# Hybrid block: recurrent, state-space and differential-attention branches, then gated feed-forward

A Trainium2 kernel in Tile, and a series of changes to it. Each change is traced through the code, then its result is given.

The kernel computes one block for 512 latent and 256 context tokens of width 1024: a modulated norm, three branches that are gated and summed into `zacc`, an output projection, and a convolved gated feed-forward. `split` turns an operand into a `hi` and a `lo` float32r tile, so that a product of split operands is three matmuls accumulated in one PSUM bank. The phases are Python generators; `run` issues steps of a main generator and spreads the steps of a fill generator between them, and whatever fill is left is drained by `for _ in fill: pass`. PSUM is divided into two `pl0` and two `pl1` banks and four more that serve either as `ps` tiles or as two double-bank `sc` tiles. SBUF tiles share slots by tag (`t2` has 13, `t3` nine, `y` four), and all semaphores are derived from the order in which the code reads and writes the tiles.

## The kernel

This version passes the check below. Parts that the changes do not touch are left out, as marked.

~~~python
import math
from contextlib import ExitStack
import numpy as np
import concourse.bass as bass
import concourse.tile as tile
from concourse import mybir
from concourse.masks import make_identity
F32 = mybir.dt.float32
F32R = mybir.dt.float32r
I32 = mybir.dt.int32
AF = mybir.ActivationFunctionType
ALU = mybir.AluOpType
AX = mybir.AxisListType
PSUM = bass.MemoryType.PSUM
P = 128
D = 1024
NK = D // P
T = 512
TC = 256
NT = T + TC
FF = 2816
NF = FF // P
EPS = 1e-6
NEG = -1.0e30
LAM_INIT = 0.8 - 0.6 * math.exp(0.0)
C_QM, C_KM, C_VM, C_OM, C_GM = 0, 512, 1024, 1536, 2048
C_AQ, C_AK, C_AV, C_Z, C_X = 2064, 2576, 3088, 3600, 4112
C_B, C_C, C_DT, C_G = 4624, 4880, 5136, 5152
R_BM, R_MCW, R_MCB, R_SCW, R_SCB = 0, 48, 72, 80, 104
R3_MN, R3_SN, R3_SUB, R3_G = 4, 8, 12, 16
def build(tc, a, out):
    nc = tc.nc
    V, S, G, PE = nc.vector, nc.scalar, nc.gpsimd, nc.tensor
    es = ExitStack()
    def pool(name, bufs, space=None):
        kw = {"space": space} if space is not None else {}
        return tc.tile_pool(name=name, bufs=bufs, **kw)
    cst = es.enter_context(pool("cst", 1))
    wp = es.enter_context(pool("wp", 2))
    pl_pool = es.enter_context(pool("pl", 1, PSUM))
    ps_pool = []
    def open_ps(nps, nsc):
        if ps_pool:
            ps_pool.pop().close()
        st = ExitStack()
        ps_pool.append(st)
        st.tl = st.enter_context(pool("ps", nps, PSUM)) if nps else None
        st.sc = st.enter_context(pool("sc", nsc, PSUM)) if nsc else None
    open_ps(4, 0)
    lane = [None]
    turn = [0]
    NBK = (2, 2)
    def psl():
        w = lane[0]
        if w is None:
            turn[0] = (turn[0] + 1) % 4
            w = (0, 1, 0, 1)[turn[0]]
        return pl_pool.tile([P, 512], F32, tag="pl%d" % w, name="pl%d" % w, bufs=NBK[w])
    def pss():
        if ps_pool[0].tl is None:
            return psl()
        return ps_pool[0].tl.tile([P, 512], F32, tag="ps", name="psx")
    def mm(o, l, r, start=True, stop=True):
        return PE.matmul(o, l, r, start=start, stop=stop)
    def tt(eng, o, x, y, op):
        eng.tensor_tensor(out=o, in0=x, in1=y, op=op)
    def stt(o, x, sc, y, op0, op1):
        V.scalar_tensor_tensor(out=o, in0=x, scalar=sc, in1=y, op0=op0, op1=op1)
    def ts(eng, o, x, s1, s2=None, op0=ALU.mult, op1=ALU.add):
        if s2 is None:
            eng.tensor_scalar(out=o, in0=x, scalar1=s1, scalar2=None, op0=op0)
        else:
            eng.tensor_scalar(out=o, in0=x, scalar1=s1, scalar2=s2, op0=op0, op1=op1)
    def act(o, x, f, bias=None, scale=None, accum=None):
        kw = {}
        if bias is not None:
            kw["bias"] = bias
        if scale is not None:
            kw["scale"] = scale
        if accum is not None:
            kw["accum_out"] = accum
        return S.activation(o, x, f, **kw)
    mrow = cst.tile([P, 256], F32, name="mrow")
    ident = cst.tile([P, P], F32, name="ident")
    make_identity(nc, ident)
    identr = cst.tile([P, P], F32R, name="identr")
    V.tensor_copy(identr, ident)
    I2 = cst.tile([P, 64], F32R, name="I2")
    tt(V, I2, ident[:, 0:64], ident[:, 64:128], ALU.add)
    masks = cst.tile([P, 2, P], F32, name="masks")
    G.memset(masks, 0.0)
    G.affine_select(out=masks[:, 0, :], in_=masks[:, 0, :], compare_op=ALU.is_ge, fill=NEG, base=0,
                    pattern=[[1, P]], channel_multiplier=-1)
    G.affine_select(out=masks[:, 1, :], in_=masks[:, 1, :], compare_op=ALU.is_ge, fill=NEG, base=0,
                    pattern=[[-1, P]], channel_multiplier=1)
    rsn = [0]
    def rstd(o, ssq, n, inv):
        rsn[0] += 1
        tg = "rs%d" % (rsn[0] % 3)
        x = cst.tile([P, 80], F32, tag=tg, name=tg, bufs=1)
        x, t = x[:, 0:n], x[:, 40:40 + n]
        ts(V, x, ssq, inv, EPS, ALU.mult, ALU.add)
        ts(V, o.bitcast(I32), x.bitcast(I32), -0.5, 1597463007.0, ALU.mult, ALU.add)
        ts(V, x, x, -0.5)
        for _ in range(3):
            tt(V, t, x, o, ALU.mult)
            tt(V, t, t, o, ALU.mult)
            stt(o, t, 1.5, o, ALU.add, ALU.mult)
    MT = cst.tile([P, 4, NK, 2], F32, name="MT")
    A1 = cst.tile([P, NK, 2], F32, name="A1")
    A2 = cst.tile([P, NK], F32, name="A2")
    scl = cst.tile([P, NK, 32], F32, name="scl")
    PT = cst.tile([P, 3, P], F32, name="PT")
    ssq2 = cst.tile([P, 4, 4], F32, name="ssq2")
    rsq2 = cst.tile([P, 4], F32, name="rsq2")
    lamcol = cst.tile([P, 4], F32, name="lamcol")
    subcol = cst.tile([P, 1], F32, name="subcol")
    gcol = cst.tile([P, 8], F32, name="gcol")
    NG = cst.tile([P, 16], F32, name="NG")
    def run(main, n_main=1, fill=(), n_fill=0, hp=0, lanes=False):
        main, fill = iter(main), iter(fill)
        done = i = 0
        while True:
            lane[0] = 1 if lanes else None
            with tc.high_priority(hp) if hp else ExitStack():
                end = next(main, "end") == "end"
            if end:
                break
            lane[0] = 0 if lanes else None
            i += 1
            while done < n_fill * i / n_main:
                if next(fill, "end") == "end":
                    done = n_fill
                    break
                done += 1
        for _ in fill:
            pass
        lane[0] = None
    sp = [0]
    def split(hi, lo, src):
        S.copy(hi, src)
        sp[0] += 1
        tt(G if sp[0] % 3 == 0 else V, lo, src, hi.bitcast(F32), ALU.subtract)
    def wpiece(w, k0, nk, c0, nc_):
        r = wp.tile([P, 1024], F32, tag="wr", name="wr", bufs=2).rearrange("p (k c) -> p k c", c=nc_)
        lo = wp.tile([P, 1024], F32R, tag="wl", name="wl", bufs=4).rearrange("p (k c) -> p k c", c=nc_)
        nc.sync.dma_start(r, w.rearrange("(k p) c -> p k c", p=P)[:, k0:k0 + nk, c0:c0 + nc_])
        hi = wp.tile([P, 1024], F32R, tag="wh", name="wh", bufs=4).rearrange("p (k c) -> p k c", c=nc_)
        split(hi, lo, r)
        return hi, lo
    w_in = a["w_in"][0]
    def wcol(c0):
        return wpiece(w_in, 0, NK, c0, P)
    def wblk(w, c0):
        return [wpiece(w, 0, 4, c0, 256), wpiece(w, 4, 4, c0, 256)]
    def proj_part(w, pl, pc, ks):
        hi, lo = w
        for k in ks:
            for n, (wt, v) in enumerate(((hi, 0), (hi, 1), (lo, 0))):
                st, sp_ = k == 0 and n == 0, k == NK - 1 and n == 2
                if pl is not None:
                    mm(pl, wt[:, k, :], hlat[v][:, k, :], st, sp_)
                if pc is not None:
                    mm(pc[:, 0:TC], wt[:, k, :], hctx[v][:, k, :], st, sp_)
    def proj_cm(w, lat=True, ctxt=False):
        pl = psl() if lat else None
        pc = psl() if ctxt else None
        proj_part(w, pl, pc, range(NK))
        return pl, pc
    pre = {}
    def proj_w(c0, lat=True, ctxt=False):
        return pre.pop(c0) if c0 in pre else proj_cm(wcol(c0), lat, ctxt)
    NS, NE, HP1, EX = 2, 3, 0, 3
    W = D // NS
    KW, QW = W // P, W // 256
    xp = es.enter_context(pool("xp", 1))
    hp = es.enter_context(pool("hp", 1))
    hlat = [hp.tile([P, NK, T], F32R, tag="hl%d" % v, name="hl%d" % v) for v in range(2)]
    hct = hp.tile([P, 2, NK, TC], F32R, tag="hc", name="hct")
    hctx = [hct[:, v] for v in range(2)]
    last = [None, None]
    def mod_cols(s, slot, m):
        tp = pss()
        for c in range(2):
            PE.transpose(out=tp[:, c * P:(c + 1) * P], in_=m[:, c * P:(c + 1) * P], identity=ident)
        for c in range(2):
            tt(V, MT[:, slot].rearrange("p (q c) r -> p q c r", c=2)[:, :, c, :],
               tp[:, c * P:(c + 1) * P].rearrange("p (q r) -> p q r", r=32)[:, :, 0:2],
               PT[:, 0, s * 8:s * 8 + 8].rearrange("p (q c) -> p q c", c=2)[:, :, c:c + 1].broadcast_to([P, 4, 2]), ALU.add)
    def mod_bc(s, bm, m, dst, mul=1.0):
        G.memset(bm, 0.0)
        for q in range(4):
            nc.sync.dma_start(bm[32 * q:32 * q + 1, :], a["b_mod"][0:1, s * D + q * 256:s * D + (q + 1) * 256])
        tt(V, m, m, bm, ALU.add)
        for q in range(4):
            ps = pss()
            mm(ps[:, 0:256], ident[:, 32 * q:32 * q + 1].broadcast_to([P, P]), m)
            act(dst[:, q * 256:(q + 1) * 256], ps[:, 0:256], AF.Copy, scale=mul)
    wgs = ExitStack()
    wgp = wgs.enter_context(pool("wgp", 1))
    with pool("ph0", 1) as p0:
        crow = p0.tile([32, P], F32, name="crow")
        nc.sync.dma_start(crow[0:8, :], a["c"][0].rearrange("(r c) -> r c", c=P))
        nc.sync.dma_start(crow[8:16, :], a["c_ctx"].rearrange("(r c) -> r c", c=P))
        wv = w_in.rearrange("(k p) c -> p k c", p=P)
        wgr = wgp.tile([P, NK, 32], F32, name="wgr")
        nc.sync.dma_start(wgr[:, :, 0:16], wv[:, :, C_GM:C_GM + 16])
        nc.sync.dma_start(wgr[:, :, 16:32], wv[:, :, C_DT:C_DT + 16])
        xs = p0.tile([P, 6, D], F32, name="xs")
        for i in range(3):
            src = a["ctx"][0] if i == 0 else a["x"][0, (i - 1) * 256:i * 256]
            nc.sync.dma_start(xs[:, 2 * i:2 * i + 2, :], src.rearrange("(j p) c -> p j c", p=P))
            if i == 0:
                nc.sync.dma_start(crow[16:24, :], a["norm1_g"][0].rearrange("(r c) -> r c", c=P))
                nc.sync.dma_start(crow[24:32, :], a["norm2_g"][0].rearrange("(r c) -> r c", c=P))
        V.memset(scl, 0.0)
        tp = pss()
        PE.transpose(out=tp[:, 0:32], in_=crow, identity=ident[0:32, 0:32])
        act(scl[:, :, 0:2], tp[:, 0:16].rearrange("p (r k) -> p k r", r=2), AF.Silu)
        V.tensor_copy(NG, tp[:, 16:32])
        ssq = p0.tile([P, 6], F32, name="ssq")
        rs = p0.tile([P, 6], F32, name="rs")
        xT = p0.tile([P, NK, NT], F32, name="xT")
        for i in range(3):
            for t in (2 * i, 2 * i + 1):
                junk = p0.tile([P, D], mybir.dt.bfloat16, tag="junk", name="junk", bufs=1)
# ... lines 227 to 230 left out
            for k in range(0, NK, 2):
                tp = pss()
                for n in range(4):
                    PE.transpose(out=tp[:, n * P:(n + 1) * P], in_=xs[:, 2 * i + n % 2, (k + n // 2) * P:(k + n // 2 + 1) * P],
                                 identity=ident)
                o = xT[:, k:k + 2, i * 256:(i + 1) * 256]
                if k % 4:
                    V.tensor_copy(o, tp.rearrange("p (k c) -> p k c", k=2))
                else:
                    S.copy(o, tp.rearrange("p (k c) -> p k c", k=2))
        wg = wgp.tile([P, NK, P], F32, name="wg")
        wgh = wgp.tile([P, NK, P], F32R, name="wgh")
        wgl = wgp.tile([P, NK, P], F32R, name="wgl")
        V.memset(wg, 0.0)
        prm = p0.tile([P, 3, P], F32, name="prm")
        V.memset(prm[:, 2, :], 0.0)
        V.memset(prm[96:128, 0, :], 0.0)
        def prow(which, r0, src):
            G.dma_start(prm[r0:r0 + src.shape[0], which, :], src)
        def rows(name):
            x = a[name][0]
            if len(x.shape) == 1:
                return x.rearrange("(r c) -> r c", c=P)
            return x.rearrange("k (r c) -> (k r) c", c=P)
        def grow(r, off, src):
            G.dma_start(prm[r:r + 1, 2, :].rearrange("o (d x) -> o d x", x=32)[:, off // 32:off // 32 + 2,
                                                                               off % 32:off % 32 + src.shape[2]], src)
# ... lines 258 to 273 left out
        def pt(w):
            tp = pss()
            PE.transpose(out=tp[:, 0:P], in_=prm[:, w, :], identity=ident)
            V.tensor_copy(PT[:, w, :], tp[:, 0:P])
# ... lines 278 to 282 left out
        def h_part(n):
            ps = pss() if n else psl()
            for k in range(NK):
                r = p0.tile([P, 2, W], F32, tag="wm", name="wm", bufs=20 // QW // 2)
# ... lines 287 to 294 left out
            R = 64 * QW
            m = p0.tile([P, 256], F32, tag="xw", name="msb", bufs=3)
# ... lines 297 to 346 left out
    def proj_tm(w, t):
        pl = psl()
        h_, t0 = (hctx, t) if t < 2 else (hlat, t - 2)
        tsl = slice(t0 * P, (t0 + 1) * P)
        for k in range(NK):
            hi, lo = w[k // 4]
            for n, (wt, v) in enumerate(((hi, 0), (lo, 0), (hi, 1))):
                mm(pl[:, 0:256], h_[v][:, k, tsl], wt[:, k % 4, :], k == 0 and n == 0, k == NK - 1 and n == 2)
        return pl[:, 0:256]
    def conv3(o, u, n, w0, w1, w2, b=None):
        if b is None:
            act(o, u, AF.Copy, scale=w1) if not hasattr(w1, "shape") else act(o, u, AF.Identity, scale=w1)
        else:
            act(o, u, AF.Identity, scale=w1, bias=b)
        stt(o[:, 1:n], u[:, 0:n - 1], w0, o[:, 1:n], ALU.mult, ALU.add)
        stt(o[:, 0:n - 1], u[:, 1:n], w2, o[:, 0:n - 1], ALU.mult, ALU.add)
    def pcol(which, r):
        return PT[:, which, r:r + 1]
# ... lines 365 to 372 left out
    def zx(name):
        return xp.tile([P, T], F32, tag="zx", name=name, bufs=8)
    zacc = [zx("zacc") for _ in range(NK)]
    def t2(dt=F32):
        return up.tile([P, 512], dt, tag="t2", name="t2", bufs=13)
    def t3(dt=F32):
        return up.tile([P, 780], dt, tag="t3", name="t3", bufs=9)
    def c4(dt=F32):
        return up.tile([P, 1040], dt, tag="c4", name="c4", bufs=2)
    def xw():
        return up.tile([P, 256], F32, tag="xw", name="xw", bufs=3)
    def ybuf():
        return yp.tile([P, 1024], F32R, tag="y", name="y", bufs=4)
    def ytile():
        y_ = ybuf()
        return y_[:, 0:T], y_[:, T:2 * T]
    def junk(n):
        return up.tile([P, 256], mybir.dt.bfloat16, tag="jk", name="jk", bufs=2)[:, 0:n]
    def sm(n):
        return up.tile([P, 40], F32, tag="sm", name="sm", bufs=9)[:, 0:n]
    def v3(x, c, n=None):
        return (x if n is None else x[:, 0:n]).rearrange("p (j c) -> p j c", c=c)
    def to_cm(y, col):
        tp = pss()
        for j in range(4):
            PE.transpose(out=tp[:, j * P:(j + 1) * P], in_=y[:, j, :], identity=ident)
        hi, lo = ytile()
        act(hi, tp, AF.Identity, scale=col)
        stt(lo, tp, col, hi.bitcast(F32), ALU.mult, ALU.subtract)
        return hi, lo
    def conv_b(o, u, n, wrow, brow, ci):
        conv3(o, u, n, pcol(0, wrow + ci), pcol(0, wrow + 8 + ci), pcol(0, wrow + 16 + ci), pcol(0, brow + ci))
    TA = t3()[:, 0:NT].rearrange("p (t c) -> p t c", c=P)
    TB = v3(t2(), P)
    DEC = t2()[:, 0:384].rearrange("p (a b) -> p a b", b=6)
    NM2 = t2(F32R)
    dbc = up.tile([P, 8], F32, name="dbc")
    G.dma_start(dbc, a["s_d"].broadcast_to([P, 8]))
    def lam_prep():
        lp = xw().rearrange("p (j f) -> p j f", f=64)
        G.dma_start(lp, a["a_lambda"].rearrange("o j f -> o (j f)").broadcast_to([P, 256]).rearrange("p (j f) -> p j f", f=64))
        lv = lp.rearrange("p (i j) f -> p i j f", j=2)
        lq = up.tile([P, P], F32, tag="kw", name="lq", bufs=4).rearrange("p (i f) -> p i f", f=64)
        tt(V, lq, lv[:, :, 0, :], lv[:, :, 1, :], ALU.mult)
        V.tensor_reduce(out=lamcol[:, 0:2], in_=lq, op=ALU.add, axis=AX.X)
        act(lamcol[:, 0:2], lamcol[:, 0:2], AF.Exp)
        tt(V, lamcol[:, 2:3], lamcol[:, 1:2], lamcol[:, 0:1], ALU.subtract)
        ts(V, lamcol[:, 2:3], lamcol[:, 2:3], -LAM_INIT, None, ALU.add)
    def gate_rows():
        H = slice(64, 128)
        L_ = slice(0, 64)
        I_ = t3()[0:64, 0:NT]
        X = t3()[:, 0:NT]
# ... lines 426 to 429 left out
        E = t3()[:, 0:NT]
# ... lines 431 to 433 left out
        U = t3()[:, 0:NT]
        ts(V, U[H], E[H], 1.0, None, ALU.add)
        LN = t3()[:, 0:NT]
# ... lines 437 to 443 left out
        L = t3()[0:64, 0:NT]
# ... lines 445 to 447 left out
        LD = t3()[0:64, 0:NT]
# ... lines 449 to 456 left out
        F = t3()[0:64, 0:NT]
        M = t3()[0:64, 0:NT]
        def scan(o, d0, d1, init, op0, op1):
            V.tensor_tensor_scan(out=o, data0=d0, data1=d1, initial=init, op0=op0, op1=op1)
# ... lines 461 to 467 left out
        def t6(x):
            return x.rearrange("p (t c) -> p t c", c=P)
# ... lines 470 to 476 left out
        NM = t3()[0:64, 0:NT]
# ... lines 478 to 503 left out
        on = up.tile([P, P], F32, tag="kw", name="on", bufs=4)[0:64]
# ... lines 505 to 519 left out
    KSC = 128.0 ** -0.5
    SEQ_T = ((0, 1, 2, 3, 4), (1, 0, 5, 4, 3))
    SEG = ((0, TC), (TC, NT))
    def conv_all(o, pl, pc, wrow, brow, ci):
        conv_b(o[:, 0:TC], pc[:, 0:TC], TC, wrow, brow, ci)
        conv_b(o[:, TC:NT], pl, T, wrow, brow, ci)
    def m_proj(hq, st):
        st["q"], st["k"], st["v"] = [], [], []
        def vals():
            for _ in range(2 - len(st["v"])):
                v = v3(t3(), 130)
                G.memset(v[:, :, 128:130], 1.0)
                st["v"].append(v)
        if hq == 0:
            vals()
        for hh in range(2):
            h = 2 * hq + hh
            pl, _ = proj_w(C_QM + h * P)
            q = t2()
            conv_b(q, pl, T, R_MCW, R_MCB, h)
            st["q"].append(q)
            yield
            pl, pc = proj_w(C_KM + h * P, True, True)
            k = t3()[:, 0:NT]
            conv_all(k, pl, pc, R_MCW, R_MCB, 4 + h)
            st["k"].append(k)
            yield
        if hq:
            for x in st["q"] + st["k"]:
                act(x, x, AF.Silu)
        w = wblk(w_in, C_VM + hq * 256)
        vals()
        for t in range(6):
            pt = proj_tm(w, t)
            for hh in range(2):
                S.copy(st["v"][hh][:, t, 0:P], pt[:, hh * P:(hh + 1) * P])
            if t % 2:
                yield
    def m_core(hq, st, ys):
        hb = [v3(t2(), P) for _ in range(2)]
        sq = sm(8)
        for hh in range(2):
# ... lines 562 to 571 left out
            for i in range(5):
                for d in range(2):
                    t = SEQ_T[d][i]
                    kw = up.tile([P, P], F32, tag="kw", name="kw", bufs=4)
# ... lines 576 to 636 left out
    def s_proj(g, st):
        xT_ = []
        for ct in range(2):
            pl, pc = proj_cm(wcol(C_X + g * 256 + ct * P), True, True)
            x = t3()[:, 0:NT]
            conv_all(x, pl, pc, R_SCW, R_SCB, g * 2 + ct)
            xT_.append(x)
            yield
        pl, pc = proj_cm(wcol(C_B + g * P), True, True)
        BT = st["B"] = t3()[:, 0:NT]
        conv_all(BT, pl, pc, R_SCW, R_SCB, 4 + g)
        yield
        pl, _ = proj_cm(wcol(C_C + g * P))
        CT = st["C"] = t2()
        conv_b(CT, pl, T, R_SCW, R_SCB, 6 + g)
        for x in xT_ + [BT, CT]:
            act(x, x, AF.Silu)
        yield
        st["x"] = []
        st["Bk"] = v3(t3(), P, 768)
        for x in xT_ + [BT]:
            dst = st["Bk"] if x is BT else v3(t3(), P, 768)
            if x is not BT:
                st["x"].append(dst)
            for t0, n in ((0, 4), (4, 2)):
                tp = psl()
                for t in range(n):
                    PE.transpose(out=tp[:, t * P:(t + 1) * P], in_=x[:, (t0 + t) * P:(t0 + t + 1) * P], identity=ident)
                S.copy(dst[:, t0:t0 + n, :], v3(tp, P, n * P))
        yield
    def s_core(g, st, ys):
# ... lines 668 to 717 left out
        for j in range(4):
# ... lines 719 to 731 left out
            for ct in range(2):
                cs = slice(ct * P, (ct + 1) * P)
                xd = up.tile([P, P], F32, tag="kw", name="xd", bufs=4)
# ... lines 735 to 747 left out
        yield
    def a_proj(p, st):
        for nm_, c0, tl, mk in (("k", C_AK, range(6), t3), ("q", C_AQ, range(2, 6), t2), ("v", C_AV, range(6), t3)):
            w = wblk(w_in, c0 + p * 256)
            if p == 1 and nm_ != "q":
                mk = lambda: ybuf().bitcast(F32)
            dst = [v3(mk(), P, len(tl) * P) for _ in range(2)]
            st[nm_] = dst
            for t in tl:
                pt = proj_tm(w, t)
                for hh in range(2):
                    S.copy(dst[hh][:, t - tl[0], :], pt[:, hh * P:(hh + 1) * P])
                yield
    def a_prep(p, st):
        sq = sm(40)
        parts = []
        for hh in range(2):
            parts += [(st["q"][hh], 0, 4, 0, True, hh * 20), (st["k"][hh], 0, 2, 1, False, hh * 20 + 8),
                      (st["k"][hh], 2, 4, 1, True, hh * 20 + 12)]
        for src, t0, n, wch, _, c0 in parts:
            x = src[:, t0:t0 + n, :].rearrange("p t (i c) -> p (t i) c", c=64)
            j2 = t2()[:, 0:n * P]
            act(j2, src[:, t0:t0 + n, :].rearrange("p t c -> p (t c)"), AF.Square)
            V.tensor_reduce(out=sq[:, c0:c0 + 2 * n], in_=v3(j2, 64), op=ALU.add, axis=AX.X)
            tt(G, x, x, gqk[:, wch, :].unsqueeze(1).broadcast_to([P, 2 * n, 64]), ALU.mult)
            yield
        rstd(sq, sq, 40, 1.0 / 64)
        for src, t0, n, wch, rot, c0 in parts:
            x = src[:, t0:t0 + n, :].rearrange("p t (i c) -> p (t i) c", c=64)
            tt(V, x, x, sq[:, c0:c0 + 2 * n].unsqueeze(2).broadcast_to([P, 2 * n, 64]), ALU.mult)
            if not rot:
                yield
                continue
            j2 = t2()
            xv = src[:, t0:t0 + n, :].rearrange("p t (i x w f) -> p t i x w f", i=2, x=2, w=2)
            jv = j2.rearrange("p (t i x w f) -> p t i x w f", t=4, i=2, x=2, w=2)
            sv = rope[:, :, 1, :].rearrange("p t (x w f) -> p t x w f", x=2, w=2)
            for i in range(2):
                for w in range(2):
                    tt(V, jv[:, :, i, :, w, :], xv[:, :, i, :, 1 - w, :], sv[:, :, :, w, :], ALU.mult)
            xx = src[:, t0:t0 + n, :].rearrange("p t (i c) -> p t i c", c=64)
            tt(G, xx, xx, rope[:, :, 0, :].unsqueeze(2).broadcast_to([P, 4, 2, 64]), ALU.mult)
            x1_ = src[:, t0:t0 + n, :].rearrange("p t c -> p (t c)")
            tt(V, x1_, x1_, j2, ALU.add)
            yield
    def a_keys(st):
        st["k2"] = []
        for hh in range(2):
            kf = st["k"][hh]
            k2 = [t3(F32R)[:, 0:NT] for _ in range(2)]
            for t0, n in ((0, 4), (4, 2)):
                for i in range(2):
                    ev = t2(F32R)[:, 0:n * P].rearrange("p (t r c) -> p t r c", t=n, r=2)
                    src = kf[:, t0:t0 + n, i * 64:(i + 1) * 64]
                    V.tensor_copy(ev[:, :, 0, :], src)
                    tt(V, ev[:, :, 1, :], src, ev[:, :, 0, :].bitcast(F32), ALU.subtract)
                    tp = psl().bitcast(F32R)
                    for t in range(n):
                        PE.transpose(out=tp[:, t * P:(t + 1) * P], in_=ev[:, t].rearrange("p r c -> p (r c)"), identity=identr)
                    S.copy(k2[i][:, t0 * P:(t0 + n) * P], tp[:, 0:n * P])
                    yield
            st["k2"].append(k2)
    LAG = 1
    def a_core(p, st, of):
        so = sm(8)
        def queries(hh, j):
            e = t2(F32R).rearrange("p (v i r c) -> p v i r c", v=2, i=2, r=2)
            src = st["q"][hh][:, j, :].rearrange("p (i c) -> p i c", i=2).unsqueeze(2).broadcast_to([P, 2, 2, 64])
            V.tensor_copy(e[:, 0], src)
            tt(V, e[:, 1], src, e[:, 0].bitcast(F32), ALU.subtract)
            tp = psl().bitcast(F32R)
            for n in range(4):
                PE.transpose(out=tp[:, n * P:(n + 1) * P], in_=e[:, n // 2, n % 2].rearrange("p r c -> p (r c)"), identity=identr)
            q_ = t2(F32R)
            S.copy(q_, tp)
            return v3(q_, P)
        def scores(hh, j, q2):
            k2 = st["k2"][hh]
            mx = sm(8)
            pr = [(t3() if i == 0 or p == 1 else c4())[:, 0:768] for i in range(2)]
            for i in range(2):
                sc = ps_pool[0].sc.tile([P, 1024], F32, tag="sc", name="sc")
                for c0, c1 in ((0, 512), (512, 768)):
                    for v in range(2):
                        mm(sc[:, c0:c1], q2[:, 2 * v + i, :], k2[i][:, c0:c1], v == 0, v == 1)
                V.tensor_reduce(out=mx[:, i:i + 1], in_=sc[:, 0:768], op=ALU.max, axis=AX.X, negate=True)
                act(pr[i], sc[:, 0:768], AF.Exp, bias=mx[:, i:i + 1], scale=1.0, accum=mx[:, 2 + i:3 + i])
            V.reciprocal(mx[:, 4:6], mx[:, 2:4])
            stt(mx[:, 6:7], mx[:, 2:3], lamcol[:, 2:3], mx[:, 5:6], ALU.mult, ALU.mult)
            stt(pr[0], pr[1], mx[:, 6:7], pr[0], ALU.mult, ALU.add)
            return pr[0], mx
        def values(hh, j, p0, mx):
            pt_ = v3(t3(), P, 768)
            for t0, n in ((0, 4), (4, 2)):
                tp = psl()
                for t in range(n):
                    PE.transpose(out=tp[:, t * P:(t + 1) * P], in_=p0[:, (t0 + t) * P:(t0 + t + 1) * P], identity=ident)
                S.copy(pt_[:, t0:t0 + n, :], v3(tp, P, n * P))
            yield
            av = psl()
            for t in range(6):
                mm(av[:, 0:P], pt_[:, t, :], st["v"][hh][:, t, :], t == 0, t == 5)
            oo = of[hh][:, j, :]
            act(oo, av[:, 0:P], AF.Identity, scale=mx[:, 4:5])
            act(junk(P), oo, AF.Square, accum=so[:, hh * 4 + j:hh * 4 + j + 1])
        todo = [(hh, j) for hh in range(2) for j in range(4)]
        q2 = queries(*todo[0])
        prev = []
        for n, hj in enumerate(todo):
            nxt = queries(*todo[n + 1]) if n + 1 < 8 else None
            prev.append(hj + scores(*hj, q2))
            yield
            if len(prev) > LAG:
                yield from values(*prev.pop(0))
            q2 = nxt
        for x in prev:
            yield
            yield from values(*x)
        rstd(so, so, 8, 1.0 / P)
        for hh in range(2):
            tt(V, of[hh], of[hh], so[:, hh * 4:hh * 4 + 4].unsqueeze(2).broadcast_to([P, 4, P]), ALU.mult)
        yield
    def gates(b, dst):
        for dt in range(NK):
            gl_, _ = proj_cm(wcol(C_G + b * D + dt * P))
            act(dst[:, dt, :], gl_, AF.Tanh, scale=0.5)
            yield
    def merge(b, wname, ys, first, zh=None, zl=None, sg_all=None):
        wv = a[wname][0]
        for dt in range(NK):
            if sg_all is None:
                gl_, _ = proj_cm(wcol(C_G + b * D + dt * P))
                sg = t2()
                act(sg, gl_, AF.Tanh, scale=0.5)
                yield
            else:
                sg = sg_all[:, dt, :]
            if dt % 2 == 0:
                wb = wpiece(wv, 0, 4, dt * P, 256)
            pp = psl()
            cs = slice((dt % 2) * P, (dt % 2 + 1) * P)
            for k in range(4):
                for n, (wt, yt) in enumerate(((wb[0], ys[k][0]), (wb[0], ys[k][1]), (wb[1], ys[k][0]))):
                    mm(pp, wt[:, k, cs], yt, k == 0 and n == 0, k == 3 and n == 2)
            if first:
                stt(zacc[dt], sg, 1.0, pp, ALU.add, ALU.mult)
            else:
                stt(sg, sg, 1.0, pp, ALU.add, ALU.mult)
                tt(G if zh is None else V, zacc[dt], zacc[dt], sg, ALU.add)
            if zh is not None:
                split(zh[dt], zl[dt], zacc[dt])
            yield
    def chain(*gs):
        for g_ in gs:
            yield from g_
    def weave(g_, h_, n):
        for _ in g_:
            yield
            yield from take(h_, n)
        yield from h_
    def take(g_, n):
        for _ in range(n):
            if next(g_, "end") == "end":
                return
            yield
    def mods(s, rt, m, then=None):
        ps = pss()
        for k in range(NK):
            for h in range(2):
                r = rt()
                nc.sync.dma_start(r, a["w_mod"][0, k * P:(k + 1) * P, s * D + h * T:s * D + (h + 1) * T])
                for q in range(2):
                    mm(ps[64 * h + 32 * q:64 * h + 32 * q + 32, 0:256], scl[:, k, :], r[:, q * 256:(q + 1) * 256], k == 0, k == NK - 1)
            if k % 2:
                yield
        if m is None:
            m = xw()
        S.copy(m, ps[:, 0:256])
        if then is not None:
            then(m)
    ym, ysd, ya = [], [], []
    m0, m1, s0, s1, a0, a1 = ({} for _ in range(6))
    NP_M, NB_M, NP_S, NB_S, NP_A, NR = 7, 15, 5, 11, 16, 13
    run(m_proj(0, m0), NP_M, gate_rows(), NR)
    run(m_core(0, m0, ym), NB_M, m_proj(1, m1), NP_M)
    run(m_core(1, m1, ym), NB_M, s_proj(0, s0), NP_S)
    lam_prep()
    run(s_core(0, s0, ysd), NB_S, chain(s_proj(1, s1), merge(0, "w_branch_m", ym, True)), 16 + NP_S)
    run(s_core(1, s1, ysd), NB_S, a_proj(0, a0), NP_A)
    rope = t2().rearrange("p (t i c) -> p t i c", t=4, i=2)
    nc.sync.dma_start(rope, a["rope"])
    gqk = up.tile([P, P], F32, tag="kw", name="gqk", bufs=4).rearrange("p (i c) -> p i c", i=2)
    G.dma_start(gqk[:, 0, :], a["a_qnorm_g"].broadcast_to([P, 64]))
    G.dma_start(gqk[:, 1, :], a["a_knorm_g"].broadcast_to([P, 64]))
    ts(V, gqk[:, 0, :], gqk[:, 0, :], 0.125)
    of0 = [v3(t2(), P) for _ in range(2)]
    run(chain(a_prep(0, a0), a_keys(a0)), 20, weave(merge(2, "w_branch_s", ysd, False), mods(2, t2, mrow), 1), 20)
    open_ps(0, 2)
    run(a_core(0, a0, of0), 17, weave(a_proj(1, a1), mods(3, t2, None, lambda m: mod_cols(3, 2, m)), 1), 20)
    of1 = [v3(t2(), P) for _ in range(2)]
    sga = hp.tile([P, NK, T], F32, tag="hc", name="sga")
    mb = c4()[:, 0:D]
    def of_cm(ofs):
        for o_ in ofs:
            ya.append(to_cm(o_, subcol))
            yield
    run(chain(a_prep(1, a1), a_keys(a1), of_cm(of0), a_core(1, a1, of1)), 39,
        weave(gates(1, sga), mods(4, t2, None, lambda m: mod_cols(4, 3, m)), 1), 18, 1000, True)
    mod_bc(2, xw(), mrow, mb, 0.5)
    open_ps(4, 0)
    run(of_cm(of1))
    zh_ = [t2(F32R) for _ in range(8)]
    zl_ = [t3(F32R)[:, 0:T] for _ in range(8)]
    run(merge(1, "w_branch_a", ya, False, zh_, zl_, sga))
    x1 = [[None, None] for _ in range(4)]
    for half in range(2):
        for j in range(4):
            x1[j][half] = zx("x1")
            nc.sync.dma_start(x1[j][half], a["x"][0, j * P:(j + 1) * P, half * 512:(half + 1) * 512])
    stt(A2, MT[:, 3, :, 0], 1.0, NG[:, 8:16], ALU.add, ALU.mult)
    h2h, h2l = [hp.tile([P, NK, T], F32R, tag="hl%d" % v, name="h2%d" % v) for v in range(2)]
    xn = hp.tile([P, 4, D], F32, tag="hc", name="xn")
    def norm2(half, nt):
        js = (2 * half, 2 * half + 1)
        hs = slice(half * 256, half * 256 + 256)
        rs2 = rsq2[:, 2 * half:2 * half + 2]
        V.tensor_reduce(out=rs2, in_=ssq2[:, js[0]:js[0] + 2, :], op=ALU.add, axis=AX.X)
# ... lines 975 to 978 left out
        for k in range(NK):
            tp = pss() if half else psl()
            for n, j in enumerate(js):
                PE.transpose(out=tp[:, n * P:(n + 1) * P], in_=xn[:, j, k * P:(k + 1) * P], identity=ident)
            t_ = nt()
            act(h2h[:, k, hs], tp[:, 0:256], AF.Identity, scale=A2[:, k:k + 1], bias=MT[:, 2, k, 0:1])
            ts(V, t_, tp[:, 0:256], A2[:, k:k + 1], MT[:, 2, k, 0:1], ALU.mult, ALU.add)
            tt(G if k % 2 else V, h2l[:, k, hs], t_, h2h[:, k, hs].bitcast(F32), ALU.subtract)
    wo = {}
    for blk, js in ((0, (0, 1, 2, 3)), (1, (0, 1, 2, 3)), (2, (0, 1)), (3, (0, 1)), (2, (2, 3)), (3, (2, 3))):
        if blk not in wo:
            wo[blk] = wblk(a["w_out"][0], blk * 256)
        w = wo[blk]
        for j in js:
            ps = pss()
            for k in range(NK):
                hi, lo = w[k // 4]
                for n, (zt, wt) in enumerate(((zh_, hi), (zh_, lo), (zl_, hi))):
                    mm(ps[:, 0:256], zt[k][:, j * P:(j + 1) * P], wt[:, k % 4, :], k == 0 and n == 0, k == NK - 1 and n == 2)
            t_ = xw()
            xc = x1[j][blk // 2][:, (blk % 2) * 256:(blk % 2 + 1) * 256]
            tt(V, t_, ps[:, 0:256], mb[:, blk * 256:(blk + 1) * 256], ALU.mult)
            tt(V, xc, xc, t_, ALU.add)
            act(junk(256), xc, AF.Square, accum=ssq2[:, j, blk:blk + 1])
        if blk == 2 and js[0] == 2:
            with tc.high_priority(1000):
                norm2(0, lambda: t2()[:, 0:256])
    br.close()
    ys_.close()
    fp = es.enter_context(pool("fp", 1))
    def ft():
        return fp.tile([P, T], F32, tag="ft", name="ft", bufs=4)
    def up_mm(ps, w, cs):
        hi, lo = w
        for k in range(NK):
            for n, (wt, ht) in enumerate(((hi, h2h), (hi, h2l), (lo, h2h))):
                mm(ps[:, cs], wt[:, k, :], ht[:, k, cs], k == 0 and n == 0, k == NK - 1 and n == 2)
    def w_up(f, ct):
        return wpiece(a["w_up"][0], 0, NK, ct * FF + f * P, P)
    def fcol(r):
        return PT[:, 1, r:r + 1] if r < 128 else PT[:, 2, r - 128:r - 127]
    first = [(f, ct) for f in range(2) for ct in range(2)]
    fw = []
    for x in first:
        sp[0] = 2
        fw.append(w_up(*x))
    fps = [psl() for _ in first]
    for half in range(2):
        if half:
            with tc.high_priority(1000):
                norm2(1, lambda: ft()[:, 0:256])
        for ps, w in zip(fps, fw):
            up_mm(ps, w, slice(half * 256, half * 256 + 256))
    fa = es.enter_context(pool("fa", 1))
    ah = fa.tile([P, NF, T], F32R, name="ah")
    al = fa.tile([P, NF, T], F32R, name="al")
    fc = hp.tile([P, 4, D], F32, tag="hc", name="fc")
    m5 = [0]
    def wm5():
        m5[0] += 1
        return fc[:, 2 + m5[0] // 2 % 2, (m5[0] % 2) * T:(m5[0] % 2 + 1) * T]
    md = mods(5, wm5, mrow)
    for f in range(NF):
        cv = []
        for ct in range(2):
            if f < 2:
                ps = fps[2 * f + ct]
            else:
                ps = psl()
                up_mm(ps, w_up(f, ct), slice(0, T))
            t_ = ft()
            c = ct * NF + f
            conv3(t_, ps, T, fcol(c), fcol(44 + c), fcol(88 + c))
            cv.append(t_)
        act(cv[1], cv[1], AF.Silu)
        tt(V, cv[0], cv[0], cv[1], ALU.mult)
        split(ah[:, f, :], al[:, f, :], cv[0])
        if f > 3:
            next(md, None)
    mb = fc[:, 0, :]
    mod_bc(5, fc[:, 1, 0:256], mrow, mb)
    for half in range(2):
        parts = [(j, 0, 512, pss()) for j in range(4 - half)]
        if half:
            parts += [(3, 0, 256, pss()), (3, 256, 512, psl())]
        for f0 in range(0, NF, 2):
            hi, lo = wpiece(a["w_down"][0], f0, 2, half * 512, 512)
            for j, c0, c1, po in parts:
                js = slice(j * P, (j + 1) * P)
                for k in range(2):
                    f = f0 + k
                    for n, (at, wt) in enumerate(((ah, hi), (ah, lo), (al, hi))):
                        mm(po[:, 0:c1 - c0], at[:, f, js], wt[:, k, c0:c1], f == 0 and n == 0, f == NF - 1 and n == 2)
        for j, c0, c1, po in parts:
            t_ = ft()[:, 0:c1 - c0]
            c = slice(half * 512 + c0, half * 512 + c1)
            tt(V, t_, po[:, 0:c1 - c0], mb[:, c], ALU.mult)
            tt(V, t_, t_, x1[j][half][:, c0:c1], ALU.add)
            nc.sync.dma_start(out[0, j * P:(j + 1) * P, c], t_)
    ps_pool.pop().close()
    es.close()
_INS = ['x', 'c', 'ctx', 'c_ctx', 'w_mod', 'b_mod', 'norm1_g', 'norm2_g', 'w_in', 'm_conv_w', 'm_conv_b', 'm_igate_b',
        'm_fgate_b', 'm_norm_g', 'a_qnorm_g', 'a_knorm_g', 'a_lambda', 'a_subln_g', 's_conv_w', 's_conv_b', 's_dt_bias',
        's_a_log', 's_d', 's_norm_g', 'w_branch_m', 'w_branch_a', 'w_branch_s', 'w_out', 'w_up', 'ffn_conv_w', 'w_down']
def _consts():
    pos = np.arange(T)
# ... lines 1085 to 1098 left out
def kernel(**inputs):
    import concourse.bacc as bacc
    from concourse.bass_utils import run_bass_kernel_spmd
    nc = bacc.Bacc("TRN2", target_bir_lowering=False, num_devices=1)
    feeds = {n: np.ascontiguousarray(inputs[n]) for n in _INS}
    feeds.update(_consts())
    arrays, aps = {}, {}
    for n, v in feeds.items():
        arrays[f"in_{n}_dram"] = v
        aps[n] = nc.dram_tensor(f"in_{n}_dram", v.shape, mybir.dt.from_np(v.dtype), kind="ExternalInput").ap()
    out = nc.dram_tensor("out_0_dram", (1, T, D), F32, kind="ExternalOutput").ap()
# ... lines 1110 to 1114 left out
~~~

## The check

Each version is built for the chip and then run in the instruction-level simulator with its race detector on. The run must end, and the outputs must be finite and agree with the reference within bounds. A version can fail by a data race (a PSUM bank conflict among them), a semaphore race, a deadlock, NaN or inf, wrong values, a read of memory that it has not written, or a refusal by the build. The simulator fills memory that was never written with NaN and refuses most reads of bytes that still belong to an earlier tile. Tile gives a tile its slot at its first write; tiles of one tag take their slots in the order in which the code first writes them, while other ready work may be reordered; a deadlock over slots is found when the kernel is built.

## Change 1, to the kernel above

~~~diff
--- before.py
+++ after.py
@@ -807,7 +807,7 @@
                     S.copy(k2[i][:, t0 * P:(t0 + n) * P], tp[:, 0:n * P])
                     yield
             st["k2"].append(k2)
-    LAG = 1
+    LAG = 2
     def a_core(p, st, of):
         so = sm(8)
         def queries(hh, j):
@@ -867,21 +867,41 @@
         for hh in range(2):
             tt(V, of[hh], of[hh], so[:, hh * 4:hh * 4 + 4].unsqueeze(2).broadcast_to([P, 4, P]), ALU.mult)
         yield
-    def gates(b, dst):
+    def pair(wv, ys, k0, dt, wb):
+        if dt % 4 == 0:
+            wb[:] = wpiece(wv, k0, 2, dt * P, 512)
+        pp = psl()
+        cs = slice((dt % 4) * P, (dt % 4 + 1) * P)
+        for k in range(2):
+            for n, (wt, yt) in enumerate(((wb[0], ys[k0 + k][0]), (wb[0], ys[k0 + k][1]), (wb[1], ys[k0 + k][0]))):
+                mm(pp, wt[:, k, cs], yt, k == 0 and n == 0, k == 1 and n == 2)
+        return pp
+    def merge_first(b, wname, ys, sg):
+        wb = []
         for dt in range(NK):
             gl_, _ = proj_cm(wcol(C_G + b * D + dt * P))
-            act(dst[:, dt, :], gl_, AF.Tanh, scale=0.5)
-            yield
-    def merge(b, wname, ys, first, zh=None, zl=None, sg_all=None):
+            act(sg[:, dt, :], gl_, AF.Tanh, scale=0.5)
+            yield
+            pp = pair(a[wname][0], ys, 0, dt, wb)
+            t_ = t2()
+            stt(t_, sg[:, dt, :], 1.0, pp, ALU.add, ALU.mult)
+            tt(G, zacc[dt], zacc[dt], t_, ALU.add)
+            yield
+    def merge_last(wname, ys, sg, zh, zl):
+        wb = []
+        for dt in range(NK):
+            pp = pair(a[wname][0], ys, 2, dt, wb)
+            stt(sg[:, dt, :], sg[:, dt, :], 1.0, pp, ALU.add, ALU.mult)
+            tt(V, zacc[dt], zacc[dt], sg[:, dt, :], ALU.add)
+            split(zh[dt], zl[dt], zacc[dt])
+            yield
+    def merge(b, wname, ys, first):
         wv = a[wname][0]
         for dt in range(NK):
-            if sg_all is None:
-                gl_, _ = proj_cm(wcol(C_G + b * D + dt * P))
-                sg = t2()
-                act(sg, gl_, AF.Tanh, scale=0.5)
-                yield
-            else:
-                sg = sg_all[:, dt, :]
+            gl_, _ = proj_cm(wcol(C_G + b * D + dt * P))
+            sg = t2()
+            act(sg, gl_, AF.Tanh, scale=0.5)
+            yield
             if dt % 2 == 0:
                 wb = wpiece(wv, 0, 4, dt * P, 256)
             pp = psl()
@@ -893,9 +913,7 @@
                 stt(zacc[dt], sg, 1.0, pp, ALU.add, ALU.mult)
             else:
                 stt(sg, sg, 1.0, pp, ALU.add, ALU.mult)
-                tt(G if zh is None else V, zacc[dt], zacc[dt], sg, ALU.add)
-            if zh is not None:
-                split(zh[dt], zl[dt], zacc[dt])
+                tt(G, zacc[dt], zacc[dt], sg, ALU.add)
             yield
     def chain(*gs):
         for g_ in gs:
@@ -926,6 +944,7 @@
         if then is not None:
             then(m)
     ym, ysd, ya = [], [], []
+    NA, EB = 8, 0
     m0, m1, s0, s1, a0, a1 = ({} for _ in range(6))
     NP_M, NB_M, NP_S, NB_S, NP_A, NR = 7, 15, 5, 11, 16, 13
     run(m_proj(0, m0), NP_M, gate_rows(), NR)
@@ -951,14 +970,15 @@
         for o_ in ofs:
             ya.append(to_cm(o_, subcol))
             yield
-    run(chain(a_prep(1, a1), a_keys(a1), of_cm(of0), a_core(1, a1, of1)), 39,
-        weave(gates(1, sga), mods(4, t2, None, lambda m: mod_cols(4, 3, m)), 1), 18, 1000, True)
+    run(of_cm(of0))
+    run(chain(a_prep(1, a1), a_keys(a1), a_core(1, a1, of1)), 37,
+        weave(merge_first(1, "w_branch_a", ya, sga), mods(4, t2, None, lambda m: mod_cols(4, 3, m)), 1), 22, 1000, True)
     mod_bc(2, xw(), mrow, mb, 0.5)
     open_ps(4, 0)
     run(of_cm(of1))
     zh_ = [t2(F32R) for _ in range(8)]
     zl_ = [t3(F32R)[:, 0:T] for _ in range(8)]
-    run(merge(1, "w_branch_a", ya, False, zh_, zl_, sga))
+    run(merge_last("w_branch_a", ya, sga, zh_, zl_))
     x1 = [[None, None] for _ in range(4)]
     for half in range(2):
         for j in range(4):
~~~

The change splits the last merge into `merge_first` and `merge_last`, runs `of_cm(of0)` ahead of `a_prep(1, a1)`, and sets `LAG` to 2. Two things are to be checked: whether the nine `t3` slots cover `a_core` at the longer lag, and whether `ya`'s first tiles get `y` slots without waiting on `a_keys` work queued behind `merge_first`'s `t_` in tag `t2`.

The keys of `a_core(1, …)` hold four `t3` tiles, and with `LAG = 2` three `pr[0]`, one `pr[1]` and one `pt_` make nine. In `a_core(0, …)` four `k2`, two `v` and three `pr[0]` make nine, and `pt_` inherits the slot of the `pr[0]` just transposed into PSUM. The nine slots cover the lag.

`a_proj(1, a1)` fills all four `y` slots: two `k`, two `v`. `run(of_cm(of0))` now comes first, so `ya[0]` waits until `a_prep` and `a_keys` have read a `k` tile for the last time. In the next `run`, 22 fill steps over 37 put gate 0 after main step 1, a `mods` step after step 2, and `pair` with `t_` after step 4. The fifth and sixth `j2` and every `ev` follow that `t_` in tag `t2`.

The circle closes: `t_` is first written from `pp`; `pp` needs `ya[0]` and `ya[1]`; they need `y` slots; those need `j2` and `ev`; these may not be written before `t_`. Later gates queue behind `pp` in `pl0` and keep their weight slots, and `x1` waits for `zacc`.

Verdict: it deadlocks.

Result: the version deadlocked.

~~~text
DeadlockException: Deadlock detected!
Tile x1_7330 (needed by I-7331, InstDMACopy from kernel.py::986) is waiting for a slot of tag 'zx' of pool 'xp' (bufs=8); all of that tag's slots are held by zacc_646, zacc_647, zacc_648, zacc_649, zacc_650, zacc_651, zacc_652, zacc_653.
Tile y_6180 (needed by I-6181, InstActivation from kernel.py::82) is waiting for a slot of tag 'y' (without tag= or offset=, a tile's tag is its name) of pool 'yp' (bufs=4); all of that tag's slots are held by y_5254, y_5255, y_5899, y_5900.
Tile wh_6621 (needed by I-6622, InstTensorCopy from kernel.py::141) is waiting for a slot of tag 'wh' (without tag= or offset=, a tile's tag is its name) of pool 'wp' (bufs=4); all of that tag's slots are held by wh_6260, wh_6321, wh_6441, wh_6515.
[cut]
~~~

## Change 2, to the kernel above

This one passes the check and is taken as given; a later change starts from it.

~~~diff
--- before.py
+++ after.py
@@ -82,6 +82,8 @@
         return S.activation(o, x, f, **kw)
     mrow = cst.tile([P, 256], F32, name="mrow")
     ident = cst.tile([P, P], F32, name="ident")
+    ones = cst.tile([P, 1], F32, name="ones")
+    V.memset(ones, 1.0)
     make_identity(nc, ident)
     identr = cst.tile([P, P], F32R, name="identr")
     V.tensor_copy(identr, ident)
@@ -131,6 +133,7 @@
             while done < n_fill * i / n_main:
                 if next(fill, "end") == "end":
                     done = n_fill
+                    lanes = False
                     break
                 done += 1
         for _ in fill:
@@ -179,19 +182,7 @@
     hct = hp.tile([P, 2, NK, TC], F32R, tag="hc", name="hct")
     hctx = [hct[:, v] for v in range(2)]
     last = [None, None]
-    def mod_cols(s, slot, m):
-        tp = pss()
-        for c in range(2):
-            PE.transpose(out=tp[:, c * P:(c + 1) * P], in_=m[:, c * P:(c + 1) * P], identity=ident)
-        for c in range(2):
-            tt(V, MT[:, slot].rearrange("p (q c) r -> p q c r", c=2)[:, :, c, :],
-               tp[:, c * P:(c + 1) * P].rearrange("p (q r) -> p q r", r=32)[:, :, 0:2],
-               PT[:, 0, s * 8:s * 8 + 8].rearrange("p (q c) -> p q c", c=2)[:, :, c:c + 1].broadcast_to([P, 4, 2]), ALU.add)
-    def mod_bc(s, bm, m, dst, mul=1.0):
-        G.memset(bm, 0.0)
-        for q in range(4):
-            nc.sync.dma_start(bm[32 * q:32 * q + 1, :], a["b_mod"][0:1, s * D + q * 256:s * D + (q + 1) * 256])
-        tt(V, m, m, bm, ALU.add)
+    def mod_bc(m, dst, mul=1.0):
         for q in range(4):
             ps = pss()
             mm(ps[:, 0:256], ident[:, 32 * q:32 * q + 1].broadcast_to([P, P]), m)
@@ -807,7 +798,7 @@
                     S.copy(k2[i][:, t0 * P:(t0 + n) * P], tp[:, 0:n * P])
                     yield
             st["k2"].append(k2)
-    LAG = 1
+    LAG = 2
     def a_core(p, st, of):
         so = sm(8)
         def queries(hh, j):
@@ -910,21 +901,30 @@
             if next(g_, "end") == "end":
                 return
             yield
-    def mods(s, rt, m, then=None):
-        ps = pss()
-        for k in range(NK):
-            for h in range(2):
+    def mods(s, rt, at, then):
+        for h in range(2):
+            ac = at()
+            G.memset(ac, 0.0)
+            nc.sync.dma_start(ac[0:1, :], a["b_mod"][0:1, s * D + h * T:s * D + (h + 1) * T])
+            for k in range(NK):
                 r = rt()
                 nc.sync.dma_start(r, a["w_mod"][0, k * P:(k + 1) * P, s * D + h * T:s * D + (h + 1) * T])
-                for q in range(2):
-                    mm(ps[64 * h + 32 * q:64 * h + 32 * q + 32, 0:256], scl[:, k, :], r[:, q * 256:(q + 1) * 256], k == 0, k == NK - 1)
-            if k % 2:
+                stt(ac, r, scl[:, k, 0:1], ac, ALU.mult, ALU.add)
                 yield
-        if m is None:
-            m = xw()
-        S.copy(m, ps[:, 0:256])
-        if then is not None:
-            then(m)
+            then(h, ac)
+    def to_row(h, ac):
+        ps = pss()
+        for q in range(2):
+            r0 = 64 * h + 32 * q
+            mm(ps[r0:r0 + 32, 0:256], ones.broadcast_to([P, 32]), ac[:, q * 256:(q + 1) * 256])
+        S.copy(mrow[64 * h:64 * h + 64], ps[64 * h:64 * h + 64, 0:256])
+    def to_col(slot):
+        def f(h, ac):
+            ps = pss()
+            for c in range(4):
+                mm(ps[:, c:c + 1], ac[:, c * P:(c + 1) * P], ones)
+            V.tensor_copy(MT[:, slot, 4 * h:4 * h + 4, 0], ps[:, 0:4])
+        return f
     ym, ysd, ya = [], [], []
     m0, m1, s0, s1, a0, a1 = ({} for _ in range(6))
     NP_M, NB_M, NP_S, NB_S, NP_A, NR = 7, 15, 5, 11, 16, 13
@@ -932,8 +932,8 @@
     run(m_core(0, m0, ym), NB_M, m_proj(1, m1), NP_M)
     run(m_core(1, m1, ym), NB_M, s_proj(0, s0), NP_S)
     lam_prep()
-    run(s_core(0, s0, ysd), NB_S, chain(s_proj(1, s1), merge(0, "w_branch_m", ym, True)), 16 + NP_S)
-    run(s_core(1, s1, ysd), NB_S, a_proj(0, a0), NP_A)
+    run(s_core(0, s0, ysd), NB_S, weave(chain(s_proj(1, s1), merge(0, "w_branch_m", ym, True)), chain(mods(2, t2, t2, to_row)), 1), 32 + NP_S)
+    run(s_core(1, s1, ysd), NB_S, weave(a_proj(0, a0), chain(mods(3, t2, t2, to_col(2)), mods(4, t2, t2, to_col(3))), 1), 2 * NP_A)
     rope = t2().rearrange("p (t i c) -> p t i c", t=4, i=2)
     nc.sync.dma_start(rope, a["rope"])
     gqk = up.tile([P, P], F32, tag="kw", name="gqk", bufs=4).rearrange("p (i c) -> p i c", i=2)
@@ -941,9 +941,9 @@
     G.dma_start(gqk[:, 1, :], a["a_knorm_g"].broadcast_to([P, 64]))
     ts(V, gqk[:, 0, :], gqk[:, 0, :], 0.125)
     of0 = [v3(t2(), P) for _ in range(2)]
-    run(chain(a_prep(0, a0), a_keys(a0)), 20, weave(merge(2, "w_branch_s", ysd, False), mods(2, t2, mrow), 1), 20)
+    run(chain(a_prep(0, a0), a_keys(a0)), 20, merge(2, "w_branch_s", ysd, False), 16)
     open_ps(0, 2)
-    run(a_core(0, a0, of0), 17, weave(a_proj(1, a1), mods(3, t2, None, lambda m: mod_cols(3, 2, m)), 1), 20)
+    run(a_core(0, a0, of0), 17, a_proj(1, a1), 16)
     of1 = [v3(t2(), P) for _ in range(2)]
     sga = hp.tile([P, NK, T], F32, tag="hc", name="sga")
     mb = c4()[:, 0:D]
@@ -952,8 +952,8 @@
             ya.append(to_cm(o_, subcol))
             yield
     run(chain(a_prep(1, a1), a_keys(a1), of_cm(of0), a_core(1, a1, of1)), 39,
-        weave(gates(1, sga), mods(4, t2, None, lambda m: mod_cols(4, 3, m)), 1), 18, 1000, True)
-    mod_bc(2, xw(), mrow, mb, 0.5)
+        weave(gates(1, sga), iter(()), 2), 14, 1000, True)
+    mod_bc(mrow, mb, 0.5)
     open_ps(4, 0)
     run(of_cm(of1))
     zh_ = [t2(F32R) for _ in range(8)]
@@ -1037,7 +1037,8 @@
     def wm5():
         m5[0] += 1
         return fc[:, 2 + m5[0] // 2 % 2, (m5[0] % 2) * T:(m5[0] % 2 + 1) * T]
-    md = mods(5, wm5, mrow)
+    fa5 = iter((fc[:, 1, 0:T], fc[:, 1, T:2 * T]))
+    md = mods(5, wm5, lambda: next(fa5), to_row)
     for f in range(NF):
         cv = []
         for ct in range(2):
@@ -1056,7 +1057,7 @@
         if f > 3:
             next(md, None)
     mb = fc[:, 0, :]
-    mod_bc(5, fc[:, 1, 0:256], mrow, mb)
+    mod_bc(mrow, mb)
     for half in range(2):
         parts = [(j, 0, 512, pss()) for j in range(4 - half)]
         if half:
~~~

## Change 3, to the kernel above

~~~diff
--- before.py
+++ after.py
@@ -131,6 +131,7 @@
             while done < n_fill * i / n_main:
                 if next(fill, "end") == "end":
                     done = n_fill
+                    lanes = False
                     break
                 done += 1
         for _ in fill:
@@ -807,7 +808,7 @@
                     S.copy(k2[i][:, t0 * P:(t0 + n) * P], tp[:, 0:n * P])
                     yield
             st["k2"].append(k2)
-    LAG = 1
+    LAG = 2
     def a_core(p, st, of):
         so = sm(8)
         def queries(hh, j):
@@ -867,21 +868,43 @@
         for hh in range(2):
             tt(V, of[hh], of[hh], so[:, hh * 4:hh * 4 + 4].unsqueeze(2).broadcast_to([P, 4, P]), ALU.mult)
         yield
-    def gates(b, dst):
+    def pair(wv, ys, k0, dt, wb):
+        if dt % 4 == 0:
+            wb[:] = wpiece(wv, k0, 2, dt * P, 512)
+        pp = psl()
+        cs = slice((dt % 4) * P, (dt % 4 + 1) * P)
+        for k in range(2):
+            for n, (wt, yt) in enumerate(((wb[0], ys[k0 + k][0]), (wb[0], ys[k0 + k][1]), (wb[1], ys[k0 + k][0]))):
+                mm(pp, wt[:, k, cs], yt, k == 0 and n == 0, k == 1 and n == 2)
+        return pp
+    def merge_first(b, wname, ys, sg):
+        wb = []
+        for g, dt in [(True, 0), (True, 1), (True, 2), (True, 3), (False, 0), (False, 1), (True, 4), (False, 2), (False, 3),
+                      (True, 5), (False, 4), (False, 5), (True, 6), (False, 6), (True, 7), (False, 7)]:
+            if g:
+                gl_, _ = proj_cm(wcol(C_G + b * D + dt * P))
+                act(sg[:, dt, :], gl_, AF.Tanh, scale=0.5)
+            else:
+                pp = pair(a[wname][0], ys, 0, dt, wb)
+                t_ = t2()
+                stt(t_, sg[:, dt, :], 1.0, pp, ALU.add, ALU.mult)
+                tt(G, zacc[dt], zacc[dt], t_, ALU.add)
+            yield
+    def merge_last(wname, ys, sg, zh, zl):
+        wb = []
+        for dt in range(NK):
+            pp = pair(a[wname][0], ys, 2, dt, wb)
+            stt(sg[:, dt, :], sg[:, dt, :], 1.0, pp, ALU.add, ALU.mult)
+            tt(V, zacc[dt], zacc[dt], sg[:, dt, :], ALU.add)
+            split(zh[dt], zl[dt], zacc[dt])
+            yield
+    def merge(b, wname, ys, first):
+        wv = a[wname][0]
         for dt in range(NK):
             gl_, _ = proj_cm(wcol(C_G + b * D + dt * P))
-            act(dst[:, dt, :], gl_, AF.Tanh, scale=0.5)
-            yield
-    def merge(b, wname, ys, first, zh=None, zl=None, sg_all=None):
-        wv = a[wname][0]
-        for dt in range(NK):
-            if sg_all is None:
-                gl_, _ = proj_cm(wcol(C_G + b * D + dt * P))
-                sg = t2()
-                act(sg, gl_, AF.Tanh, scale=0.5)
-                yield
-            else:
-                sg = sg_all[:, dt, :]
+            sg = t2()
+            act(sg, gl_, AF.Tanh, scale=0.5)
+            yield
             if dt % 2 == 0:
                 wb = wpiece(wv, 0, 4, dt * P, 256)
             pp = psl()
@@ -893,9 +916,7 @@
                 stt(zacc[dt], sg, 1.0, pp, ALU.add, ALU.mult)
             else:
                 stt(sg, sg, 1.0, pp, ALU.add, ALU.mult)
-                tt(G if zh is None else V, zacc[dt], zacc[dt], sg, ALU.add)
-            if zh is not None:
-                split(zh[dt], zl[dt], zacc[dt])
+                tt(G, zacc[dt], zacc[dt], sg, ALU.add)
             yield
     def chain(*gs):
         for g_ in gs:
@@ -926,6 +947,7 @@
         if then is not None:
             then(m)
     ym, ysd, ya = [], [], []
+    NA, EB = 8, 0
     m0, m1, s0, s1, a0, a1 = ({} for _ in range(6))
     NP_M, NB_M, NP_S, NB_S, NP_A, NR = 7, 15, 5, 11, 16, 13
     run(m_proj(0, m0), NP_M, gate_rows(), NR)
@@ -951,14 +973,15 @@
         for o_ in ofs:
             ya.append(to_cm(o_, subcol))
             yield
-    run(chain(a_prep(1, a1), a_keys(a1), of_cm(of0), a_core(1, a1, of1)), 39,
-        weave(gates(1, sga), mods(4, t2, None, lambda m: mod_cols(4, 3, m)), 1), 18, 1000, True)
+    rest = weave(merge_first(1, "w_branch_a", ya, sga), mods(4, t2, None, lambda m: mod_cols(4, 3, m)), 1)
+    run(chain(a_prep(1, a1), a_keys(a1), of_cm(of0)), 22, take(rest, NA), NA, 1000, True)
+    run(a_core(1, a1, of1), 17 - EB, rest, 21 - NA, 1000, True)
     mod_bc(2, xw(), mrow, mb, 0.5)
     open_ps(4, 0)
     run(of_cm(of1))
     zh_ = [t2(F32R) for _ in range(8)]
     zl_ = [t3(F32R)[:, 0:T] for _ in range(8)]
-    run(merge(1, "w_branch_a", ya, False, zh_, zl_, sga))
+    run(merge_last("w_branch_a", ya, sga, zh_, zl_))
     x1 = [[None, None] for _ in range(4)]
     for half in range(2):
         for j in range(4):
~~~

The change splits the last merge into `merge_first` and `merge_last`, spreads `rest` over two `run` calls, and sets `LAG` to 2. Two things are to be checked: whether `a_keys` can free `y` slots for `ya` before any `t_` in tag `t2` depends on them, and whether the nine `t3` slots cover the `pr` and `pt_` tiles alive in `a_core`.

`a_proj(1, a1)` holds the four `y` slots as two `k` and two `v` tiles. The list in `merge_first` opens with four gates, `weave` alternates them with the four yields of `mods`, and `take(rest, NA)` stops after eight steps, so the first `run` issues no `pair`. Its 22 main steps are 12 of `a_prep`, eight of `a_keys` and two of `of_cm`. Every `j2` and `ev` thus precedes the first `t_` in tag `t2`. Fill banks come from `pl0` and `a_keys` transposes from `pl1`, so `a_keys` finishes, the `k` slots pass to `ya[0]` and `ya[1]`, and `pair` in the second `run` waits on nothing issued later. `merge_last` reads `ya[2]` and `ya[3]`, which can take the `v` slots; the two products add up in `zacc`.

In `a_core(1, …)` `prev` reaches three entries: four `k2`, three `pr[0]`, one `pr[1]` and one `pt_` are nine. In `a_core(0, …)` `pr[1]` is a `c4`; four `k2`, two `v` and three `pr[0]` are nine. There `pt_` takes the slot of the oldest `pr[0]`, whose six transposes go into two `psl()` banks and need no `t3` slot.

Verdict: it passes the check.

Result: the version passed the check.

## Change 4, on top of change 2

~~~diff
--- before.py
+++ after.py
@@ -858,7 +858,10 @@
         for hh in range(2):
             tt(V, of[hh], of[hh], so[:, hh * 4:hh * 4 + 4].unsqueeze(2).broadcast_to([P, 4, P]), ALU.mult)
         yield
-    def gates(b, dst):
+    sga = []
+    def gates(b):
+        dst = hp.tile([P, NK, T], F32, tag="hc", name="sga")
+        sga.append(dst)
         for dt in range(NK):
             gl_, _ = proj_cm(wcol(C_G + b * D + dt * P))
             act(dst[:, dt, :], gl_, AF.Tanh, scale=0.5)
@@ -918,6 +921,12 @@
             r0 = 64 * h + 32 * q
             mm(ps[r0:r0 + 32, 0:256], ones.broadcast_to([P, 32]), ac[:, q * 256:(q + 1) * 256])
         S.copy(mrow[64 * h:64 * h + 64], ps[64 * h:64 * h + 64, 0:256])
+    def to_all(dst):
+        def f(h, ac):
+            ps = pss()
+            mm(ps, ones.broadcast_to([P, P]), ac)
+            S.copy(dst[:, h * T:(h + 1) * T], ps)
+        return f
     def to_col(slot):
         def f(h, ac):
             ps = pss()
@@ -941,24 +950,25 @@
     G.dma_start(gqk[:, 1, :], a["a_knorm_g"].broadcast_to([P, 64]))
     ts(V, gqk[:, 0, :], gqk[:, 0, :], 0.125)
     of0 = [v3(t2(), P) for _ in range(2)]
-    run(chain(a_prep(0, a0), a_keys(a0)), 20, merge(2, "w_branch_s", ysd, False), 16)
+    run(chain(a_prep(0, a0), a_keys(a0)), 20, merge(2, "w_branch_s", ysd, False), 16, 1000, True)
     open_ps(0, 2)
-    run(a_core(0, a0, of0), 17, a_proj(1, a1), 16)
+    ap1 = a_proj(1, a1)
+    run(a_core(0, a0, of0), 17, take(ap1, 12), 13)
     of1 = [v3(t2(), P) for _ in range(2)]
-    sga = hp.tile([P, NK, T], F32, tag="hc", name="sga")
     mb = c4()[:, 0:D]
     def of_cm(ofs):
         for o_ in ofs:
             ya.append(to_cm(o_, subcol))
             yield
-    run(chain(a_prep(1, a1), a_keys(a1), of_cm(of0), a_core(1, a1, of1)), 39,
-        weave(gates(1, sga), iter(()), 2), 14, 1000, True)
+    rest = chain(ap1, gates(1))
+    run(chain(a_prep(1, a1), a_keys(a1), of_cm(of0)), 22, take(rest, 7), 7, 1000, True)
+    run(a_core(1, a1, of1), 17, rest, 16, 1000)
     mod_bc(mrow, mb, 0.5)
     open_ps(4, 0)
     run(of_cm(of1))
     zh_ = [t2(F32R) for _ in range(8)]
     zl_ = [t3(F32R)[:, 0:T] for _ in range(8)]
-    run(merge(1, "w_branch_a", ya, False, zh_, zl_, sga))
+    run(merge(1, "w_branch_a", ya, False, zh_, zl_, sga[0]))
     x1 = [[None, None] for _ in range(4)]
     for half in range(2):
         for j in range(4):
@@ -1037,8 +1047,9 @@
     def wm5():
         m5[0] += 1
         return fc[:, 2 + m5[0] // 2 % 2, (m5[0] % 2) * T:(m5[0] % 2 + 1) * T]
+    mb = fc[:, 0, :]
     fa5 = iter((fc[:, 1, 0:T], fc[:, 1, T:2 * T]))
-    md = mods(5, wm5, lambda: next(fa5), to_row)
+    md = mods(5, wm5, lambda: next(fa5), to_all(mb))
     for f in range(NF):
         cv = []
         for ct in range(2):
@@ -1056,8 +1067,6 @@
         split(ah[:, f, :], al[:, f, :], cv[0])
         if f > 3:
             next(md, None)
-    mb = fc[:, 0, :]
-    mod_bc(mrow, mb)
     for half in range(2):
         parts = [(j, 0, 512, pss()) for j in range(4 - half)]
         if half:
~~~

The change allocates `sga` inside `gates`, splits `a_proj(1, a1)` across two `run` calls, and fills the final `mb` directly through `to_all`. Two things are to be checked: whether `hct`'s last reads and `a1["v"]`'s writes are placed before `sga`'s first write and `values`' reads respectively, and whether `to_all` completes both halves of `mb` in `fc` before the `w_down` loop without overlapping `wm5` or `fa5`.

`a_proj` yields 16 times: six for `k`, four for `q`, six for `v`. `take(ap1, 12)` stops after `v` at `t` 0 and 1, and `proj_tm` selects `hctx` only for `t < 2`, so the last reads of `hct` are issued under `a_core(0, a0, of0)`. `rest` then runs the four remaining `v` steps before `gates(1)` creates `sga` in the single slot of tag `hc`; for that slot its first write waits for the reads of `hct`, all issued before it. `take(rest, 7)` issues four `v` steps and three gates, and `a_core(1, a1, of1)` follows in the next `run`. All `v` copies therefore precede the matmuls in `values`.

`mods(5, …)` yields 16 times, and `then(1, ac)` runs on the 17th call; `f > 3` gives 18 calls over `f` 4 to 21. A matmul computes `lhsT.T @ rhs` (the Trainium skill, "TensorE: Matmul & The Clock Gate"), so with `ones` as stationary operand every row of `ps` is the column sum of `ac`. The halves land in columns 0–511 and 512–1023 of `fc[:, 0, :]`. `fa5` uses row 1 and `wm5` rows 2 and 3, so `mb` is complete and undisturbed before the `w_down` loop.

Verdict: it passes the check.

Result: the version passed the check.

## Change 5, on top of change 4

~~~diff
--- before.py
+++ after.py
@@ -939,10 +939,11 @@
     NP_M, NB_M, NP_S, NB_S, NP_A, NR = 7, 15, 5, 11, 16, 13
     run(m_proj(0, m0), NP_M, gate_rows(), NR)
     run(m_core(0, m0, ym), NB_M, m_proj(1, m1), NP_M)
-    run(m_core(1, m1, ym), NB_M, s_proj(0, s0), NP_S)
+    run(m_core(1, m1, ym), NB_M, s_proj(0, s0), NP_S - 1)
     lam_prep()
-    run(s_core(0, s0, ysd), NB_S, weave(chain(s_proj(1, s1), merge(0, "w_branch_m", ym, True)), chain(mods(2, t2, t2, to_row)), 1), 32 + NP_S)
-    run(s_core(1, s1, ysd), NB_S, weave(a_proj(0, a0), chain(mods(3, t2, t2, to_col(2)), mods(4, t2, t2, to_col(3))), 1), 2 * NP_A)
+    run(s_core(0, s0, ysd), NB_S,
+        weave(chain(s_proj(1, s1), merge(0, "w_branch_m", ym, True)), mods(2, t2, t2, to_row), 1), 32 + NP_S, 1000)
+    run(s_core(1, s1, ysd), NB_S, weave(a_proj(0, a0), chain(mods(3, t2, t2, to_col(2)), mods(4, t2, t2, to_col(3))), 1), 26)
     rope = t2().rearrange("p (t i c) -> p t i c", t=4, i=2)
     nc.sync.dma_start(rope, a["rope"])
     gqk = up.tile([P, P], F32, tag="kw", name="gqk", bufs=4).rearrange("p (i c) -> p i c", i=2)
@@ -1067,6 +1068,8 @@
         split(ah[:, f, :], al[:, f, :], cv[0])
         if f > 3:
             next(md, None)
+    mb = fc[:, 0, :]
+    mod_bc(mrow, mb)
     for half in range(2):
         parts = [(j, 0, 512, pss()) for j in range(4 - half)]
         if half:
~~~

The change retunes fill counts, raises the priority of `s_core(0, s0, ysd)`, and calls `mod_bc(mrow, mb)` on `fc[:, 0, :]` after the `w_up` loop. Two things are to be checked: whether the first-write order of `t2` tiles can be met with `s_core` at priority 1000, and whether `mrow` holds the modulation of index 5 when that `mod_bc` writes `mb`.

`tc.high_priority(1000)` ranks instructions that are ready, while first writes within tag `t2` keep the order of the code. The `ac` tiles are first written by `G.memset` and the `r` tiles by `nc.sync.dma_start`; neither reads a tile of `s_core`. The new counts 4 and 26 only move the points where fill steps are issued, since `for _ in fill: pass` drains the remainder. Nothing at this place changes a value.

`mrow` is filled by `to_row`, which `mods(2, t2, t2, to_row)` calls for its two halves. The call for index 5 is `mods(5, wm5, lambda: next(fa5), to_all(mb))`, and `to_all` copies into `fc[:, 0, :]`, not into `mrow`. The 18 `next(md, None)` calls cover the 17 it needs, so `mb` holds modulation 5 when the loop over `f` ends.

The added `mod_bc(mrow, mb)` then selects rows 0, 32, 64 and 96 of `mrow` and writes all 1024 columns of the same `fc[:, 0, :]`. `mb` now holds modulation 2. `tt(V, t_, po[:, 0:c1 - c0], mb[:, c], ALU.mult)` gates the feed-forward result with it: every access is ordered and initialised, but the output is wrong.

Verdict: it gives wrong values.

Result: the version gave wrong values.

~~~text
output 0 (1, 512, 1024): relative error 1.123e+00 (under 2e-2 is asked for); farthest at (0, 26, 412): -24.96923828125 for 25.7711238861084
~~~
